# A change to a kernel

A Trainium2 kernel in Tile. Each change is traced through the code before it is run; then its result is given, and at the end why.

## The inputs

From the reference program:

~~~python
D_MODEL = 1024
BATCH = 1
SEQ = 256
DEPTH = 2
D_FF = 2816
NORM_EPS = 1e-6
FFN_RES_WEIGHT = 0.5
GM_WIDTH = 512
GM_GROUPS = 4
GM_CHUNK = 128
RET_HEADS = 4
RET_DK = 64
RET_DV = 128
RET_CHUNK = 128
NSA_HEADS = 8
NSA_KV = 2
NSA_REP = NSA_HEADS // NSA_KV
NSA_DH = 64
CMP_LEN = 32
CMP_STRIDE = 16
CMP_HIDDEN = 128
SLC_BLOCK = 64
N_SELECT = 16
WINDOW = 512
Q_BLOCK = 128
N_NSA_BRANCH = 3
N_MIXERS = 3
MIX_WIDTH = 512
IN_SPLITS = (GM_WIDTH, GM_WIDTH, RET_HEADS * RET_DK, RET_HEADS * RET_DK, RET_HEADS * RET_DV, RET_HEADS * RET_DV, NSA_HEADS * NSA_DH, 6 * NSA_KV * NSA_DH, N_NSA_BRANCH * NSA_HEADS)
D_IN = sum(IN_SPLITS)
BIG = 1e9
NEG = -1e30
kernel_name = 'hybrid_gmlp_retention_nsa_macaron'
_first_inputs = setup_inputs
_narrow_inputs = setup_inputs
~~~

The reference program's inputs, by name, type and shape:

~~~text
x: float32 [1, 256, 1024]
ffn1_norm: float32 [2, 1024]
ffn1_w1: float32 [2, 1024, 5632]
ffn1_w2: float32 [2, 2816, 1024]
mix_norm: float32 [2, 1024]
w_in: float32 [2, 1024, 3864]
gm_ln_g: float32 [2, 512]
gm_ln_b: float32 [2, 512]
gm_ws: float32 [2, 4, 128, 128]
gm_bs: float32 [2, 4, 128]
ret_gn_g: float32 [2, 512]
ret_gn_b: float32 [2, 512]
cmp_pos: float32 [2, 2, 32, 64]
cmp_w1: float32 [2, 2, 2048, 128]
cmp_w2: float32 [2, 2, 128, 64]
w_branch_out: float32 [2, 3, 512, 1024]
w_merge_gate: float32 [2, 1024, 3072]
b_merge_gate: float32 [2, 3072]
w_o: float32 [2, 1024, 1024]
ffn2_norm: float32 [2, 1024]
ffn2_w1: float32 [2, 1024, 5632]
ffn2_w2: float32 [2, 2816, 1024]
final_norm: float32 [1024]
~~~

## The kernel

This version passes the check below. Parts that the changes do not touch are left out, as marked.

~~~python
from contextlib import ExitStack
import concourse.bass as bass
import concourse.tile as tile
from concourse import mybir
from concourse._compat import with_exitstack
F32 = mybir.dt.float32
F32R = mybir.dt.float32r
AF = mybir.ActivationFunctionType
ALU = mybir.AluOpType
AX = mybir.AxisListType
L = 2
D = 1024
T = 256
FF = 2816
NJ = FF // 128
EPS = 1e-6
NEG = -1e30
GC = 0.7978845608028654
GS = 0.21145921592590802
# ... lines 20 to 27 stand in the diff
    tc: tile.TileContext,
    w: bass.AP,
    x: bass.AP,
    norms: bass.AP,
    gn: bass.AP,
# ... lines 33 to 45 left out
):
    nc = tc.nc
    PSUM = bass.MemoryType.PSUM
    const = ctx.enter_context(tc.tile_pool(name="const", bufs=1))
    ring = ctx.enter_context(tc.tile_pool(name="ring", bufs=1))
# ... lines 51 to 54 left out
    def nm(s):
        uid[0] += 1
        return f"{s}_{uid[0]}"
    def ctile(shape, src, eng, name, bufs=1):
        t = const.tile(shape, F32, tag=name, name=nm(name), bufs=bufs)
        eng.dma_start(t, src)
        return t
    def s4(dt=F32R):
        return act.tile([128, 4, 256], dt, tag="s4", name=nm("s4"), bufs=12)
    def x8(tag, dt=F32R):
        return act.tile([128, 8, 256], dt, tag=tag, name=nm(tag), bufs=2)
    def t2(tag="t2", bufs=TB):
        return act.tile([128, 512], F32, tag=tag, name=nm(tag), bufs=bufs)
    def small(n, tag="small", bufs=24):
        return act.tile([128, n], F32, tag=tag, name=nm(tag), bufs=bufs)
    def pmm():
        return ps.tile([128, 512], F32, tag="mm", name=nm("mm"), bufs=3)
    def psc():
        return ps.tile([128, 512], F32, tag="sc", name=nm("sc"), bufs=3)
    def pso():
        return ps.tile([128, 512], F32, tag="o", name=nm("o"), bufs=2)
    V = nc.vector
    S = nc.scalar
    G = nc.gpsimd
    clk = [0.0]
    sides = []
    def mm(o, lhsT, rhs, start, stop):
        nc.tensor.matmul(o, lhsT=lhsT, rhs=rhs, start=start, stop=stop)
        n = 1
        for d in rhs.shape[1:]:
            n *= d
        if lhsT.dtype == F32R:
            clk[0] += max(n / 2400.0, 0.107) + 0.0025
        else:
            clk[0] += max(4 * n / 2400.0, 0.214)
    def transpose(o, i):
        nc.tensor.transpose(o, i, ident)
        clk[0] += 0.109
# ... lines 93 to 105 left out
    def side(gen):
        sd = Side(gen)
        sides.append(sd)
        return sd
# ... lines 110 to 113 left out
    def finish(cond):
        while not cond():
            n = 0
            for sd in list(sides):
                if cond():
                    return
                if not sd.done and (not callable(sd.wake) or sd.wake()):
                    sd.step()
                    n += 1
            assert n
    woff = [0]
    def piece(kn, n, cuts=1, between=None):
        raw = ring.tile([128, SLOT], F32, tag="raw", name=nm("raw"), bufs=3)
        hi = ring.tile([128, SLOT], F32R, tag="hi", name=nm("hi"), bufs=4)
        lo = ring.tile([128, SLOT], F32R, tag="lo", name=nm("lo"), bufs=4)
        o, m = woff[0], kn * n
        woff[0] += 128 * m
        src = w[o:o + 128 * m].rearrange("(p f) -> p f", p=128)
        for c in range(cuts):
            if between:
                between(c)
            s_ = slice(c * m // cuts, (c + 1) * m // cuts)
            nc.sync.dma_start(raw[:, s_], src[:, s_])
            S.copy(hi[:, s_], raw[:, s_])
            V.tensor_tensor(out=lo[:, s_], in0=raw[:, s_], in1=hi[:, s_].bitcast(F32), op=ALU.subtract)
        h3 = hi[:, :m].rearrange("p (k n) -> p k n", n=n)
        l3 = lo[:, :m].rearrange("p (k n) -> p k n", n=n)
        return [(h3[:, k], l3[:, k]) for k in range(kn)]
    def mm_feat(o, wk, ak, first, last):
        n = len(wk)
        for i in range(n):
            wh, wl = wk[i]
            ah, al = ak[i]
            mm(o, lhsT=wh, rhs=ah, start=first and i == 0, stop=False)
            mm(o, lhsT=wh, rhs=al, start=False, stop=False)
            mm(o, lhsT=wl, rhs=ah, start=False, stop=last and i == n - 1)
            yield
    def mm_tok(o, wk, ak, half, first, last):
        n = len(wk)
        t = slice(half * 128, half * 128 + 128)
        for i in range(n):
            wh, wl = wk[i]
            ah, al = ak[i]
            mm(o, lhsT=ah[:, t], rhs=wh, start=first and i == 0, stop=False)
            mm(o, lhsT=ah[:, t], rhs=wl, start=False, stop=False)
            mm(o, lhsT=al[:, t], rhs=wh, start=False, stop=last and i == n - 1)
            yield
    C = {}
    g_norm = ctile([128, 7, 8], norms, nc.sync, "gnorm")
    xall = const.tile([128, 8, 256], F32, tag="x", name="x")
    xs = [xall[:, k] for k in range(8)]
    ones = const.tile([128, 128], F32, tag="ones", name="ones")
    G.memset(ones, 1.0)
# ... lines 167 to 176 stand in the diff
        if i < 6:
            st["h"], st["l"] = x8("xh"), x8("xl")
            st["a"] = [(st["h"][:, k], st["l"][:, k]) for k in range(8)]
        st["acc"] = act.tile([128, 256], F32, tag="acc", name=nm("acc"), bufs=2)
        return st
    def norm_tile(st, k):
        if st["i"] < 6:
            g = g_norm[:, st["i"], k:k + 1]
            S.activation(st["h"][:, k], xs[k], AF.Copy, scale=g)
            V.scalar_tensor_tensor(st["l"][:, k], xs[k], g, st["h"][:, k].bitcast(F32), op0=ALU.mult, op1=ALU.subtract)
        if st["n"] == 0:
            G.tensor_tensor(out=st["acc"], in0=xs[k], in1=xs[k], op=ALU.mult)
        else:
            q = act.tile([128, 256], F32, tag="sq", name=nm("sq"), bufs=1)
            G.tensor_tensor(out=q, in0=xs[k], in1=xs[k], op=ALU.mult)
            G.tensor_tensor(out=st["acc"], in0=st["acc"], in1=q, op=ALU.add)
        st["n"] += 1
    def norm_end(st, d0=4.0, d1=3.0):
# ... lines 195 to 201 left out
        G.tensor_tensor(out=r, in0=c, in1=mhalf[:, 0:2], op=ALU.pow)
# ... lines 203 to 208 left out
        R = act.tile([128, 256], F32, tag="R", name=nm("R"), bufs=2)
# ... lines 210 to 223 left out
        V.scalar_tensor_tensor(xv, p, 0.5, xv, op0=ALU.mult, op1=ALU.add)
        for k in range(d, d + n):
            norm_tile(nst, k)
    def ffn(st, nxt, first=False, at4=None):
        hs = []
        t4 = []
        def evac(j, p):
            R2 = st["R"][:, None, :].to_broadcast([128, 2, 256])
# ... lines 232 to 242 left out
        for j in range(NJ):
# ... lines 244 to 246 left out
            for half in range(2):
                if first and j == 0 and half == 0:
# ... lines 249 to 252 left out
                    wk = piece(8, 128, 4, xload)
                else:
                    wk = piece(8, 128)
# ... lines 256 to 260 left out
        for d in range(8):
# ... lines 262 to 265 left out
            for n in W2_SPLIT:
                wk = piece(n, 128)
                yield from mm_feat(o, wk, hs[k:k + n], k == 0, k + n == NJ)
                k += n
            if d >= 6:
                x_update(d, o, nst)
            elif d % 2:
                x_update(d - 1, p, nst)
# ... lines 274 to 280 stand in the diff
        V.scalar_tensor_tensor(o, q, 1.0, z, op0=ALU.add, op1=ALU.mult)
    def params(l):
        P = {}
        P["lng"] = ctile([128, 2, 512], lnp[l:l + 1].to_broadcast([128, 2, 512]), nc.sync, "lng")
        P["bsb"] = ctile([128, 4, 128], bs[l:l + 1].to_broadcast([128, 4, 128]), nc.sync, "bsb")
        P["wt"] = ctile([128, 4, 128], wst[:, l], nc.sync, "wt")
        P["w2c"] = ctile([128, 192], cw2[:, l], nc.sync, "w2c")
        P["pos"] = ctile([128, 2, 16], cpos[:, l], nc.sync, "pos")
        P["gnc"] = ctile([128, 2, 4], gn[:, l], nc.sync, "gnc")
        P["bm"] = ctile([128, 24], bmg[:, l], nc.sync, "bm")
        V.tensor_scalar(P["bm"], P["bm"], 0.5, None, op0=ALU.mult)
        for g in range(4):
            G.tensor_tensor(out=P["wt"][:, g], in0=P["wt"][:, g], in1=tri, op=ALU.mult)
        return P
    def mixer(l, st, nxt, P):
        a = st["a"]
        lng, bsb, wt, w2c, pos, gnc, bm = (P[k] for k in ("lng", "bsb", "wt", "w2c", "pos", "gnc", "bm"))
        alibi, decay, ccmp, vm = (C[k] for k in ("alibi", "decay", "ccmp", "vm"))
        c1 = []
        for i in range(2):
            for h in range(2):
# ... lines 302 to 337 stand in the diff
                nc.scalar.dma_start(dd[64:128, :, v, 0:255], c3[v * 64:v * 64 + 64, :, 1:256])
            for i in range(2):
                X = t2()
                X4 = X[:, 0:480].rearrange("p (k v n) -> p k v n", k=16, v=2)
                for v in range(2):
                    for hf in range(2):
                        V.tensor_tensor(out=X4[:, 8 * hf:8 * hf + 8, v],
                                        in0=dd[:, i, v, 16 * hf:16 * hf + 240].rearrange("p (n s) -> p s n", s=16)[:, 0:16:2],
                                        in1=pos[:, i, 8 * hf:8 * hf + 8, None].to_broadcast([128, 8, 15]), op=ALU.add)
                Xs.append(X4)
            for i in range(2):
                yield CMPD if i == 0 else 1.0
                p = psc()
                for k in range(16):
                    mm(p[:, 0:30], lhsT=c1[2 * i + k // 8][:, k % 8], rhs=Xs[i][:, k].rearrange("p v n -> p (v n)"), start=k == 0, stop=k == 15)
                h = small(64, "hid", 2)
                V.tensor_copy(h[:, 0:30], p[:, 0:30])
                gelu2(h[:, 0:30], h[:, 32:62], 30)
                hid.append(h[:, 32:62])
            for v in range(2):
                V.tensor_scalar(HX[:, :, v, 0:15], hid[1][:, None, v * 15:v * 15 + 15].to_broadcast([128, 4, 15]), 0.5, None, op0=ALU.mult)
# ... lines 359 to 479 stand in the diff
            AT = []
            for b in range(2):
                for jb in range(2):
                    ni = 256 - 128 * jb
                    p = psc()
                    p3 = p[:, 0:2 * ni].rearrange("p (h i) -> p h i", h=2)
                    mm(p3, lhsT=kTr[b][:, jb * 128:jb * 128 + 128], rhs=QZ[b][:, :, jb * 128:256], start=True, stop=True)
                    A3 = ATs[b].rearrange("p a b -> p (a b)")[:, 512 * jb:512 * jb + 2 * ni].rearrange("p (h i) -> p h i", h=2)
# ... lines 488 to 496 stand in the diff
                    for jb in range(it + 1):
                        mm(o[:, h * 128:h * 128 + 128], lhsT=AT[2 * (h // 2) + jb][:, h % 2, (it - jb) * 128:(it - jb) * 128 + 128],
                           rhs=vr[jb][:, h * 128:h * 128 + 128], start=jb == 0, stop=jb == it)
                stt = small(24, "bn", 2)
                mv = small(8)
# ... lines 502 to 515 left out
                ts_ = slice(it * 128, it * 128 + 128)
                for h in range(4):
                    hs = slice(h * 128, h * 128 + 128)
                    transpose(p[:, hs], yn[:, hs])
                for h in range(4):
                    hs = slice(h * 128, h * 128 + 128)
                    S.activation(y[:, hs], p[:, hs], AF.Identity, scale=gnc[:, 0, h:h + 1], bias=gnc[:, 1, h:h + 1])
                y3 = y.rearrange("p (h t) -> p h t", h=4)
# ... lines 524 to 530 stand in the diff
            for h in range(2):
                z = t2()
                V.tensor_scalar(z, pv[h], st["r"][:, h:h + 1], None, op0=ALU.mult)
                v2 = vls[:, 512 * h:512 * h + 512]
                gelu2(z, v2, 512)
                stt = small(6, "bn", 2)
                mv = small(2)
                V.bn_stats(stt, v2)
                V.bn_aggr(mv, stt)
                rs = small(2)
                V.tensor_scalar(rs[:, 0:1], mv[:, 1:2], 4 * EPS, None, op0=ALU.add)
                G.tensor_tensor(out=rs[:, 1:2], in0=rs[:, 0:1], in1=mhalf[:, 0:1], op=ALU.pow)
                V.tensor_scalar(v2, v2, mv[:, 0:1], rs[:, 1:2], op0=ALU.subtract, op1=ALU.mult)
                G.tensor_tensor(out=v2, in0=v2, in1=lng[:, 0], op=ALU.mult)
# ... lines 545 to 553 stand in the diff
            y = t2()
            V.tensor_tensor(out=y[:, 0:256].rearrange("p (n t) -> p n t", n=2), in0=q[:, 0:256].rearrange("p (n t) -> p n t", n=2),
                            in1=bsb[:, g:g + 1].to_broadcast([128, 2, 128]), op=ALU.add)
            V.scalar_tensor_tensor(y[:, 256:512], y[:, 0:256], 0.5, z, op0=ALU.mult, op1=ALU.mult)
            S.copy(yh[0][:, g], y[:, 256:512])
            V.tensor_tensor(out=yl[0][:, g], in0=y[:, 256:512], in1=yh[0][:, g].bitcast(F32), op=ALU.subtract)
            ev.add(f"ya{g}")
        side(compress())
        side(attention())
        side(retention())
        def feat(n, f):
            for j in range(0, n, 2):
                p = pmm()
                for i in range(2):
                    wk = piece(8, 128)
                    yield from mm_feat(p[:, i * 256:i * 256 + 256], wk, a, True, True)
                when_scaled(st, lambda j=j, p=p: f(j, p.rearrange("p (a b) -> p a b", a=2)))
        def R2():
            return st["R"][:, None, :].to_broadcast([128, 2, 256])
        def tok(nc_, n, f):
            pv = [pmm(), pmm()]
            for c in range(nc_):
                for hf in range(2):
                    wk = piece(4, n)
                    for h in range(2):
                        yield from mm_tok(pv[h][:, c * n:c * n + n], wk, a[4 * hf:4 * hf + 4], h, hf == 0, hf == 1)
            when_scaled(st, lambda: f(pv))
# ... lines 581 to 605 stand in the diff
            V.tensor_tensor(out=tb[:, 4:6], in0=o, in1=R2(), op=ALU.mult)
            ev.add("kr")
        def f_vr(pv):
            for h in range(2):
                V.tensor_scalar(vr[h], pv[h], st["r"][:, h:h + 1], None, op0=ALU.mult)
            ev.add("vr")
        def f_g(j, o):
            z, t = t2(), t2()
            V.tensor_tensor(out=z.rearrange("p (a b) -> p a b", a=2), in0=o, in1=R2(), op=ALU.mult)
            S.activation(t, z, AF.Tanh, scale=0.5)
            V.scalar_tensor_tensor(sg[:, j:j + 2].rearrange("p a b -> p (a b)"), t, 1.0, z, op0=ALU.add, op1=ALU.mult)
            if j == 2:
                ev.add("sg")
# ... lines 619 to 665 stand in the diff
                p = pmm()
            wk = piece(8, 128)
            o = p[:, d % 2 * 256:d % 2 * 256 + 256]
            yield from mm_feat(o, wk, [(mh[:, k], ml[:, k]) for k in range(8)], True, True)
# ... lines 670 to 683 left out
    st = norm_begin(0)
# ... lines 685 to 687 left out
    first = True
    for l in range(L):
        if l == 0:
# ... lines 691 to 694 left out
            def run():
                r = None
                n = 0
                while True:
# ... lines 699 to 702 left out
                    if n == 0:
                        nc.sync.dma_start(sq3, c_sq)
                        side(norm_end(st, 1.0, 3.0))
                    n += 1
                    run_sides()
            st = run()
        else:
            st = drive(ffn(st, 3 * l + 1, False, lambda: pr.__setitem__(0, params(l))))
# ... lines 711 to 716 stand in the diff
        nc.sync.dma_start(out[:, k], t[:, 0:256])
def _lay_out(inp):
    import numpy as np
    f = np.float32
    a = {k: np.ascontiguousarray(v) for k, v in inp.items()}
    parts = []
    def put(m, kn):
        n = m.shape[1]
        for k in range(0, m.shape[0], kn * 128):
            b = m[k:k + kn * 128].reshape(-1, 128, n)
            parts.append(b.transpose(1, 0, 2).reshape(-1))
# ... lines 728 to 733 left out
    def put_w1(m):
        for j in range(NJ):
            put(m[:, j * 128:(j + 1) * 128], 8)
            put(m[:, FF + j * 128:FF + (j + 1) * 128], 8)
    for l in range(L):
        put_w1(a["ffn1_w1"][l])
        put_w2(a["ffn1_w2"][l])
        wi = a["w_in"][l]
        kv = wi[:, 3072:3840].reshape(D, 6, 128)
        put(kv[:, 0], 8)
        put(kv[:, 1], 8)
        put(kv[:, 2], 8)
        put(kv[:, 4], 8)
        put(np.concatenate([kv[:, 3], kv[:, 5], wi[:, 3840:3864]], axis=1), 4)
        q = wi[:, 2560:3072].reshape(D, 2, 4, 64)
        for j in range(4):
            put(q[:, :, j].reshape(D, 128), 8)
        for c in range(2):
            put(wi[:, 512 + c * 256:768 + c * 256], 4)
        for c in range(4):
            put(wi[:, 1024 + c * 128:1152 + c * 128], 8)
        for c in range(2):
            put(wi[:, 1536 + c * 256:1792 + c * 256], 4)
        for c in range(4):
# ... lines 758 to 769 stand in the diff
        put_w2(a["ffn2_w2"][l])
    o = {}
    o["w"] = np.concatenate(parts)
    o["x"] = a["x"][0].T.reshape(8, 128, T).transpose(1, 0, 2)
    nr = [a[n][l] for l in range(L) for n in ("ffn1_norm", "mix_norm", "ffn2_norm")] + [a["final_norm"]]
    o["norms"] = np.stack(nr).reshape(7, 8, 128).transpose(2, 0, 1)
    o["gn"] = np.stack([a["ret_gn_g"], a["ret_gn_b"]], axis=1).reshape(L, 2, 4, 128).transpose(3, 0, 1, 2)
    o["bmg"] = a["b_merge_gate"].reshape(L, 24, 128).transpose(2, 0, 1)
# ... lines 778 to 780 left out
    o["cw1"] = a["cmp_w1"].reshape(L, 2, 2, 8, 128, 128).transpose(0, 1, 2, 4, 3, 5).reshape(L, 2, 2, 128, 4, 256)
    c2 = a["cmp_w2"]
    o["cw2"] = np.concatenate([c2[:, 0], c2[:, 0], c2[:, 1]], axis=2).transpose(1, 0, 2)
    o["cpos"] = a["cmp_pos"].reshape(L, 2, 16, 128).transpose(3, 0, 1, 2)
    p = np.arange(128)
    sq = np.zeros((128, 2, 128), f)
    sq[:, 0] = np.eye(128)
    sq[:, 1] = p[None, :] >= p[:, None]
# ... lines 789 to 798 stand in the diff
    o["c_decay"] = np.stack([np.where(df >= 0, np.exp(gam[h] * np.maximum(df, 0)) * 0.125, 0.0) for h in range(4)], axis=1).astype(f)
    cm = np.zeros((128, 2, 2, 4, 2, 16), f)
    for qt in range(2):
        dc = (qt * 128 + p[:, None] - (np.arange(16) * 16 + 31)[None, :]).astype(np.float64)
        ok = (dc >= 0) & (np.arange(16) < 15)[None, :]
        for j in range(4):
# ... lines 805 to 813 stand in the diff
    import numpy as np
    import concourse.bacc as bacc
    from concourse.bass_utils import run_bass_kernel_spmd
    laid = _lay_out(inputs)
    nc = bacc.Bacc("TRN2", target_bir_lowering=False, num_devices=1)
    arrays, args = {}, []
    for name in _ORDER:
        v = laid[name]
        arrays[f"in_{name}_dram"] = v
        args.append(nc.dram_tensor(f"in_{name}_dram", v.shape, mybir.dt.from_np(v.dtype), kind="ExternalInput").ap())
    args.append(nc.dram_tensor("out_0_dram", (128, 8, T), F32, kind="ExternalOutput").ap())
# ... lines 825 to 829 left out
~~~

## The check

Each version is built for the chip and then run in the instruction-level simulator with its race detector on. The run must end, and the outputs must be finite and agree with the reference within bounds. A version can fail by a data race, a semaphore race, a deadlock, NaN or inf, wrong values, a read of memory that it has not written, or a refusal by the build. The simulator fills memory that was never written with NaN and refuses most reads of bytes that still belong to an earlier tile. Tile gives a tile its slot at its first write; tiles of one tag take their slots in the order in which the code first writes them, while other ready work may be reordered; a deadlock over slots is found when the kernel is built.

## Change 1, to the kernel above

~~~diff
--- before.py
+++ after.py
@@ -20,8 +20,10 @@
 W2_SPLIT = (8, 8, 6)
 SLOT = 1120
 TB = 6
-GAP = 5.0
 CMPD = 9.0
+G_S = 3.6
+G_T = 2.2
+CLK = [0]
 @with_exitstack
 def tile_hybrid_block(
     ctx: ExitStack,
@@ -167,10 +169,15 @@
     mhalf = const.tile([128, 4], F32, tag="mhalf", name="mhalf")
     G.memset(mhalf, -0.5)
     ident = None
+    BF = mybir.dt.bfloat16
     def load_consts():
-        C["alibi"] = ctile([128, 4, 2, 256], c_alibi, nc.sync, "alibi")
+        C["alibi"] = const.tile([128, 8, 256], BF, tag="alibi", name="alibi")
+        for i in range(2):
+            tmp = s4(F32)
+            nc.sync.dma_start(tmp, c_alibi[:, 4 * i:4 * i + 4])
+            G.tensor_copy(C["alibi"][:, 4 * i:4 * i + 4], tmp)
         C["decay"] = ctile([128, 4, 256], c_decay, nc.sync, "decay")
-        C["ccmp"] = ctile([128, 2, 2, 128], c_cmp, nc.sync, "ccmp")
+        C["ccmp"] = ctile([128, 2, 2, 4, 2, 16], c_cmp, nc.sync, "ccmp")
         C["vm"] = ctile([128, 8], c_vm, nc.sync, "vm")
     def norm_begin(i):
         st = {"i": i, "n": 0, "q": []}
@@ -274,7 +281,7 @@
         side(norm_end(nst))
         return nst
     def gelu2(z, o, n):
-        q = t2("gq", 2)[:, :n]
+        q = t2()[:, :n]
         S.activation(q, z, AF.Square, scale=GS)
         V.scalar_tensor_tensor(q, q, 1.0, z, op0=ALU.add, op1=ALU.mult)
         S.activation(q, q, AF.Tanh, scale=GC)
@@ -302,36 +309,49 @@
                 t = s4(F32)
                 G.dma_start(t, cw1[l, i, h])
                 c1.append(t.rearrange("p a b -> p (a b)").rearrange("p (k n) -> p k n", n=128))
-        ta = x8("xh", F32)
+        QS = x8("xh").rearrange("p (g j) t -> p g j t", g=2)
         tb = x8("xl", F32)
-        qT = [ta[:, j] for j in range(4)]
-        KZa = ta[:, 4:8].rearrange("p (b v) t -> p b v t", b=2)
         QZa = tb[:, 0:4].rearrange("p (b v) t -> p b v t", b=2)
-        KZ = [KZa[:, b] for b in range(2)]
         QZ = [QZa[:, b] for b in range(2)]
         kTr = [tb[:, 4], tb[:, 5]]
         vr = [tb[:, 6:8].rearrange("p a b -> p (a b)"), t2("vr2", 1)]
-        for z in KZ + QZ:
+        for z in QZ:
             G.memset(z[0:64, 1], 0.0)
             G.memset(z[64:128, 0], 0.0)
-        KC = act.tile([128, 2, 16], F32, tag="kc", name=nm("kc"), bufs=1)
-        G.memset(KC, 0.0)
+        dd = s4(F32).rearrange("p (i v) t -> p i v t", i=2)
+        ATs = [s4(F32), s4(F32)]
+        sg = s4(F32)
+        vls = s4(F32).rearrange("p a b -> p (a b)")
+        gus = s4(F32).rearrange("p a b -> p (a b)")
+        VZ = [s4().rearrange("p a b -> p (a b)").rearrange("p (k b c d) -> p k b c d", k=2, b=2, c=4) for _ in range(2)]
+        for z in VZ:
+            G.memset(z[:, :, :, 1:3], 0.0)
+        KS = [act.tile([128, 2, 528], F32R, tag=f"ks{i}", name=nm("ks"), bufs=1) for i in range(2)]
+        for z in KS:
+            G.memset(z[:, :, 0:16], 0.0)
         HX = act.tile([128, 4, 2, 16], F32, tag="hx", name=nm("hx"), bufs=1)
         G.memset(HX, 0.0)
-        VC = t2("vc", 1)
-        sg = s4(F32)
-        ATs = [s4(F32), s4(F32)]
-        vls = s4(F32).rearrange("p a b -> p (a b)")
-        yh, yl = {}, {}
+        VC = t2("vc", 1).rearrange("p (j c) -> p j c", j=4)
+        yh, yl, ms = {}, {}, []
         ev = set()
         def has(*names):
             return lambda: all(n in ev for n in names)
+        def mirror(t, lo, hi):
+            f = t.bitcast(F32)
+            nc.scalar.dma_start(f[64:128, 0, lo:hi], f[0:64, 0, lo:hi])
+            nc.scalar.dma_start(f[0:64, 1, lo:hi], f[64:128, 1, lo:hi])
+        def split_k(src, lo, hi):
+            for v in range(2):
+                s_ = slice(v * 64, v * 64 + 64)
+                S.copy(KS[0][s_, v, lo:hi], src(v)[s_])
+                V.tensor_tensor(out=KS[1][s_, v, lo:hi], in0=src(v)[s_], in1=KS[0][s_, v, lo:hi].bitcast(F32), op=ALU.subtract)
+            for t in KS:
+                mirror(t, lo, hi)
         cT = t2()
         def compress():
             hid = []
             Xs = []
             yield has("cT")
-            dd = s4(F32).rearrange("p (i v) t -> p i v t", i=2)
             c3 = cT.rearrange("p (i t) -> p i t", i=2)
             for v in range(2):
                 nc.scalar.dma_start(dd[0:64, :, v], c3[v * 64:v * 64 + 64])
@@ -359,121 +379,119 @@
             yield 5.0
             p = psc()
             mm(p[:, 0:30], lhsT=w2c[:, 0:128], rhs=hid[0], start=True, stop=True)
-            for v in range(2):
-                V.tensor_scalar(KC[v * 64:v * 64 + 64, v, 0:15], p[v * 64:v * 64 + 64, v * 15:v * 15 + 15], 0.5, None, op0=ALU.mult)
+            kc = small(32, "hid", 2)
+            V.tensor_scalar(kc[:, 0:30], p[:, 0:30], 0.5, None, op0=ALU.mult)
+            split_k(lambda v: kc[:, v * 15:v * 15 + 15], 0, 15)
             p = psc()
             mm(p[:, 0:64], lhsT=HX.rearrange("p j g n -> p (j g n)"), rhs=w2c[:, 128:192], start=True, stop=True)
-            V.tensor_tensor(out=VC.rearrange("p (h d) -> p h d", d=64), in0=p[:, None, 0:64].to_broadcast([128, 8, 64]),
+            V.tensor_tensor(out=VC.rearrange("p j (g d) -> p (j g) d", d=64), in0=p[:, None, 0:64].to_broadcast([128, 8, 64]),
                             in1=vm[:, :, None].to_broadcast([128, 8, 64]), op=ALU.mult)
             ev.add("cmp")
-        vs, gate = [], []
-        def coef(sums, qt, br):
-            c = small(8)
-            V.reciprocal(c, sums)
-            V.tensor_tensor(out=c, in0=c, in1=gate[qt][:, :, br], op=ALU.mult)
-            return c
-        def weigh(o, c, Y, first):
-            o3 = o.rearrange("p (h d) -> p h d", d=64)
-            cb = c[:, :, None].to_broadcast([128, 8, 64])
-            if first:
-                V.tensor_tensor(out=Y.rearrange("p (h d) -> p h d", d=64), in0=o3, in1=cb, op=ALU.mult)
-            else:
-                t = t2()
-                V.tensor_tensor(out=t.rearrange("p (h d) -> p h d", d=64), in0=o3, in1=cb, op=ALU.mult)
-                G.tensor_tensor(out=Y, in0=Y, in1=t, op=ALU.add)
-        def attn(qt):
+        gate = []
+        os, scs = {}, {}
+        def unit(qt, g):
             qs = slice(qt * 128, qt * 128 + 128)
             nk = 128 * (qt + 1)
-            Y = t2("Y", 1)
-            if 2 not in yh:
-                yh[2], yl[2] = s4(), s4()
-            p = psc()
+            if g == 0:
+                scs[qt] = act.tile([128, 128], F32, tag="scc", name=nm("scc"), bufs=2)
+            sc4 = scs[qt].rearrange("p (j g n) -> p j g n", j=4, g=2)
+            Ps = []
             for j in range(4):
-                mm(p[:, j * 32:j * 32 + 32], lhsT=qT[j][:, qs], rhs=KC.rearrange("p g n -> p (g n)"), start=True, stop=True)
-            sc = act.tile([128, 256], F32, tag="scc", name=nm("scc"), bufs=1)
-            s3 = sc[:, 0:128].rearrange("p (h n) -> p h n", n=16)
-            V.tensor_tensor(out=sc[:, 0:128], in0=p[:, 0:128], in1=ccmp[:, 0, qt], op=ALU.add)
+                q_ = QS[:, g, j, qs]
+                if qt == 0:
+                    p = psc()
+                    for i in range(2):
+                        mm(p[:, 0:288].rearrange("p (b n) -> p b n", b=2), lhsT=q_, rhs=KS[i][:, g, 0:512].rearrange("p (b n) -> p b n", b=2)[:, :, 0:144],
+                           start=i == 0, stop=i == 1)
+                    sv = [p[:, 16:144], p[:, 160:288]]
+                else:
+                    p, p2 = psc(), psc()
+                    for i in range(2):
+                        mm(p[:, 0:272], lhsT=q_, rhs=KS[i][:, g, 0:272], start=i == 0, stop=i == 1)
+                    for i in range(2):
+                        mm(p2[:, 0:256], lhsT=q_, rhs=KS[i][:, g, 272:528], start=i == 0, stop=i == 1)
+                    sv = [p[:, 16:272], p2[:, 0:256]]
+                Pt = act.tile([128, 2, 256], F32, tag="P", name=nm("P"), bufs=5)
+                mx = small(2)
+                sm = small(2)
+                for b in range(2):
+                    V.tensor_tensor_reduce(out=Pt[:, b, 0:nk], in0=sv[b], in1=alibi[:, g * 4 + j, 256 - nk:256], scale=1.0,
+                                           scalar=-3e38, op0=ALU.add, op1=ALU.max, accum_out=mx[:, b:b + 1])
+                V.tensor_tensor(out=sc4[:, j, g], in0=p[:, 0:16], in1=ccmp[:, 0, qt, j, g], op=ALU.add)
+                V.tensor_scalar(mx, mx, -1.0, None, op0=ALU.mult)
+                for b in range(2):
+                    S.activation(Pt[:, b, 0:nk], Pt[:, b, 0:nk], AF.Exp, bias=mx[:, b:b + 1], accum_out=sm[:, b:b + 1])
+                cf = small(2)
+                V.reciprocal(cf, sm)
+                V.tensor_tensor(out=cf, in0=cf, in1=gate[qt][:, g * 4 + j, 1:3], op=ALU.mult)
+                V.tensor_scalar(Pt[:, 0, 0:nk], Pt[:, 0, 0:nk], cf[:, 0:1], None, op0=ALU.mult)
+                S.activation(Pt[:, 1, 0:nk], Pt[:, 1, 0:nk], AF.Copy, scale=cf[:, 1:2])
+                Ps.append(Pt)
+                yield G_S
+            ev.add(f"s{qt}{g}")
+            yield 2.5
+            if g == 0:
+                os[qt] = pso()
+            o = os[qt]
+            banks = [(b, kb) for b in range(2) for kb in range(qt + 1)]
+            PT = {}
+            def pv(n):
+                b, kb = banks[n]
+                ph, pl = PT.pop(n)
+                vh, vl_ = (VZ[i][:, kb, b, 2 * g:2 * g + 2].rearrange("p c d -> p (c d)") for i in range(2))
+                mm(o, lhsT=vh, rhs=ph, start=g == 0 and n == 0, stop=False)
+                mm(o, lhsT=vl_, rhs=ph, start=False, stop=False)
+                mm(o, lhsT=vh, rhs=pl, start=False, stop=False)
+            for n, (b, kb) in enumerate(banks):
+                pt = psc()
+                for j in range(4):
+                    transpose(pt[:, j * 128:j * 128 + 128], Ps[j][:, b, kb * 128:kb * 128 + 128])
+                ph = act.tile([128, 512], F32R, tag="ph", name=nm("ph"), bufs=2)
+                pl = act.tile([128, 512], F32R, tag="pl", name=nm("pl"), bufs=1)
+                S.copy(ph, pt)
+                V.tensor_tensor(out=pl, in0=pt, in1=ph.bitcast(F32), op=ALU.subtract)
+                PT[n] = (ph, pl)
+                yield G_T
+                pv(n)
+            ev.add(f"u{qt}{g}")
+        def cmp_branch(qt):
+            yield has(f"s{qt}0", f"s{qt}1")
+            sc = scs[qt]
+            s3 = sc.rearrange("p (h n) -> p h n", n=16)
             mx = small(8)
             V.tensor_reduce(out=mx, in_=s3, axis=AX.X, op=ALU.max)
             V.tensor_tensor(out=s3, in0=s3, in1=mx[:, :, None].to_broadcast([128, 8, 16]), op=ALU.subtract)
-            S.activation(sc[:, 0:128], sc[:, 0:128], AF.Exp)
-            V.tensor_tensor(out=sc[:, 0:128], in0=sc[:, 0:128], in1=ccmp[:, 1, qt], op=ALU.mult)
-            smc = small(8)
-            V.tensor_reduce(out=smc.rearrange("p (g j) -> p j g", g=2), in_=sc[:, 0:128].rearrange("p (j g n) -> p j g n", j=4, g=2), axis=AX.X, op=ALU.add)
-            V.tensor_scalar(smc, smc, 1e-30, None, op0=ALU.max)
-            cc = coef(smc, qt, 0)
-            def cmp_tail():
-                p = psc()
-                transpose(p[:, 0:128], sc[:, 0:128])
-                S.copy(sc[:, 128:256], p[:, 0:128])
-                yield 2.5
-                o = pso()
-                mm(o, lhsT=sc[:, 128:256], rhs=VC, start=True, stop=True)
-                weigh(o, cc, Y, True)
-            def scores(b, j, sm):
-                p = psc()
-                p3 = p[:, 0:2 * nk].rearrange("p (g n) -> p g n", g=2)
-                mm(p3, lhsT=qT[j][:, qs], rhs=KZ[b][:, :, 0:nk], start=True, stop=True)
-                Pt = act.tile([128, 2, 256], F32, tag="P", name=nm("P"), bufs=3)
-                mx = small(2)
-                for g in range(2):
-                    V.tensor_tensor_reduce(out=Pt[:, g, 0:nk], in0=p3[:, g], in1=alibi[:, j, g, 256 - nk:256], scale=1.0,
-                                           scalar=-3e38, op0=ALU.add, op1=ALU.max, accum_out=mx[:, g:g + 1])
-                V.tensor_scalar(mx, mx, -1.0, None, op0=ALU.mult)
-                for g in range(2):
-                    h = g * 4 + j
-                    S.activation(Pt[:, g, 0:nk], Pt[:, g, 0:nk], AF.Exp, bias=mx[:, g:g + 1], accum_out=sm[:, h:h + 1])
-                return Pt
-            def turn(Pt):
-                pt = psc()
-                for kb in range(qt + 1):
-                    for g in range(2):
-                        transpose(pt[:, (kb * 2 + g) * 128:(kb * 2 + g) * 128 + 128], Pt[:, g, kb * 128:kb * 128 + 128])
-                PT = t2("PT", 2)
-                S.copy(PT[:, 0:2 * nk], pt[:, 0:2 * nk])
-                return PT
-            def pv(o, PT, b, j):
-                for g in range(2):
-                    h = g * 4 + j
-                    for kb in range(qt + 1):
-                        mm(o[:, h * 64:h * 64 + 64], lhsT=PT[:, (kb * 2 + g) * 128:(kb * 2 + g) * 128 + 128],
-                           rhs=vs[kb][:, b * 128 + g * 64:b * 128 + g * 64 + 64], start=kb == 0, stop=kb == qt)
-            items = [(b, j) for b in range(2) for j in range(4)]
-            sm = [small(8, "sums", 4), small(8, "sums", 4)]
-            Ps, PTs, os = {}, {}, {}
-            gap = GAP
-            for s_ in range(len(items) + 2):
-                if s_ < 8:
-                    b, j = items[s_]
-                    Ps[s_] = scores(b, j, sm[b])
-                    yield gap / 3
-                if 0 <= s_ - 1 < 8:
-                    PTs[s_ - 1] = turn(Ps.pop(s_ - 1))
-                    yield gap / 3
-                if s_ == 0:
-                    yield 1.0
-                    yield from cmp_tail()
-                if 0 <= s_ - 2 < 8:
-                    b, j = items[s_ - 2]
-                    if j == 0:
-                        os[b] = pso()
-                    pv(os[b], PTs.pop(s_ - 2), b, j)
-                    if j == 3:
-                        weigh(os[b], coef(sm[b], qt, 1 + b), Y, False)
-                    yield gap / 3
-            yield 3.0
+            S.activation(sc, sc, AF.Exp)
+            V.tensor_tensor(out=sc, in0=sc, in1=ccmp[:, 1, qt].rearrange("p j g n -> p (j g n)"), op=ALU.mult)
+            sm = small(8)
+            V.tensor_reduce(out=sm, in_=s3, axis=AX.X, op=ALU.add)
+            V.tensor_scalar(sm, sm, 1e-30, None, op0=ALU.max)
+            V.reciprocal(sm, sm)
+            V.tensor_tensor(out=sm.rearrange("p (j g) -> p g j", g=2), in0=sm.rearrange("p (j g) -> p g j", g=2),
+                            in1=gate[qt][:, :, 0].rearrange("p (g j) -> p g j", g=2), op=ALU.mult)
+            V.tensor_tensor(out=s3, in0=s3, in1=sm[:, :, None].to_broadcast([128, 8, 16]), op=ALU.mult)
+            yield 5.0
             p = psc()
-            for c in range(4):
-                transpose(p[:, c * 128:c * 128 + 128], Y[:, c * 128:c * 128 + 128])
-            p3 = p.rearrange("p (c t) -> p c t", c=4)
-            S.copy(yh[2][:, :, qs], p3)
-            V.tensor_tensor(out=yl[2][:, :, qs], in0=p3, in1=yh[2][:, :, qs].bitcast(F32), op=ALU.subtract)
+            transpose(p[:, 0:128], sc)
+            ct = act.tile([128, 128], F32, tag="sct", name=nm("sct"), bufs=1)
+            S.copy(ct, p[:, 0:128])
+            yield has(f"u{qt}0", f"u{qt}1", "yalloc")
+            o = os[qt]
+            for j in range(4):
+                mm(o[:, j * 128:j * 128 + 128], lhsT=VC[:, j], rhs=ct, start=False, stop=j == 3)
+            qs = slice(qt * 128, qt * 128 + 128)
+            o3 = o.rearrange("p (j t) -> p j t", j=4)
+            S.copy(yh[2][:, :, qs], o3)
+            V.tensor_tensor(out=yl[2][:, :, qs], in0=o3, in1=yh[2][:, :, qs].bitcast(F32), op=ALU.subtract)
+            ev.add(f"yc{qt}")
         def attention():
             yield has("cmp", "q", "kz", "v")
-            yield 2.0
-            yield from attn(0)
-            yield from attn(1)
-            ev.add("yc")
+            yield 4.0
+            for qt in range(2):
+                for g in range(2):
+                    side(unit(qt, g))
+                    yield has(f"s{qt}{g}")
+                side(cmp_branch(qt))
         def retention():
             yield has("qr", "kr")
             yield 2.0
@@ -488,9 +506,10 @@
                     V.tensor_tensor(out=A3, in0=p3, in1=decay[:, 2 * b:2 * b + 2, 0:ni], op=ALU.mult)
                     AT.append(A3)
                     yield 2.5
-            yield has("vr", "sg")
+            yield has("vr", "sg", "cmp")
             yield 1.0
-            yh[1], yl[1] = s4(), s4()
+            for k in (1, 0):
+                yh[k], yl[k] = s4(), s4()
             for it in range(2):
                 o = pso()
                 for h in range(4):
@@ -524,7 +543,9 @@
                 V.tensor_tensor(out=y3, in0=y3, in1=sg[:, :, ts_], op=ALU.mult)
                 S.activation(yh[1][:, :, ts_], y3, AF.Copy, scale=0.5)
                 V.scalar_tensor_tensor(yl[1][:, :, ts_], y3, 0.5, yh[1][:, :, ts_].bitcast(F32), op0=ALU.mult, op1=ALU.subtract)
-            ev.add("yb")
+            ms.extend([s4(F32), s4(F32)])
+            yh[2], yl[2] = s4(), s4()
+            ev.update(("yb", "yalloc"))
         u2 = {}
         vl = []
         def gv_evac(pv):
@@ -545,9 +566,8 @@
                 G.tensor_tensor(out=v2, in0=v2, in1=lng[:, 1], op=ALU.add)
                 vl.append(v2)
         def gmlp(g, z):
+            yield lambda: 0 in yh
             yield 2.5
-            if 0 not in yh:
-                yh[0], yl[0] = s4(), s4()
             q = psc()
             for n in range(2):
                 mm(q[:, n * 128:n * 128 + 128], lhsT=vl[n][:, g * 128:g * 128 + 128], rhs=wt[:, g], start=True, stop=True)
@@ -581,25 +601,43 @@
         def f_c(i, o):
             V.tensor_tensor(out=cT.rearrange("p (a b) -> p a b", a=2), in0=o, in1=R2(), op=ALU.mult)
             ev.add("cT")
-        def f_split(dst, done):
-            def f(j, o):
-                for v in range(2):
-                    s_ = slice(v * 64, v * 64 + 64)
-                    V.tensor_tensor(out=dst[s_, :, v], in0=o[s_], in1=R2()[s_], op=ALU.mult)
-                ev.add(done)
-            return f
+        def f_qr(j, o):
+            for v in range(2):
+                s_ = slice(v * 64, v * 64 + 64)
+                V.tensor_tensor(out=QZa[s_, :, v], in0=o[s_], in1=R2()[s_], op=ALU.mult)
+            ev.add("qr")
+        def f_k(j, o):
+            kf = t2()
+            V.tensor_tensor(out=kf.rearrange("p (a b) -> p a b", a=2), in0=o, in1=R2(), op=ALU.mult)
+            split_k(lambda v: kf, 16, 528)
+            ev.add("kz")
         def f_v(pv):
             for h in range(2):
-                t = act.tile([128, 280], F32, tag="vs", name=nm("vs"), bufs=2)
-                V.tensor_scalar(t, pv[h][:, 0:280], st["r"][:, h:h + 1], None, op0=ALU.mult)
-                vs.append(t)
-                gt = t[:, 256:280]
-                S.activation(gt, gt, AF.Tanh, scale=0.5)
+                t = t2()
+                V.tensor_scalar(t[:, 0:280], pv[h][:, 0:280], st["r"][:, h:h + 1], None, op0=ALU.mult)
+                t4 = t[:, 0:256].rearrange("p (b c d) -> p b c d", b=2, c=2)
+                for b in range(2):
+                    S.copy(VZ[0][:, h, b, 0:4:3], t4[:, b])
+                    V.tensor_tensor(out=VZ[1][:, h, b, 0:4:3], in0=t4[:, b], in1=VZ[0][:, h, b, 0:4:3].bitcast(F32), op=ALU.subtract)
+                gt = small(24, "gate", 2)
+                S.activation(gt, t[:, 256:280], AF.Tanh, scale=0.5)
                 V.tensor_scalar(gt, gt, 0.5, 0.5, op0=ALU.mult, op1=ALU.add)
                 gate.append(gt.rearrange("p (h b) -> p h b", b=3))
             ev.add("v")
         def f_q(j, o):
-            V.scalar_tensor_tensor(ta[:, j:j + 2], o, 0.125, R2(), op0=ALU.mult, op1=ALU.mult)
+            qf = t2()
+            q3 = qf.rearrange("p (a b) -> p a b", a=2)
+            V.scalar_tensor_tensor(q3, o, 0.125, R2(), op0=ALU.mult, op1=ALU.mult)
+            ql = act.tile([128, 2, 256], F32, tag="ql", name=nm("ql"), bufs=1)
+            for v in range(2):
+                s_ = slice(v * 64, v * 64 + 64)
+                S.copy(QS[s_, v, j:j + 2], q3[s_])
+                V.tensor_tensor(out=ql[s_], in0=q3[s_], in1=QS[s_, v, j:j + 2].bitcast(F32), op=ALU.subtract)
+            qh = act.tile([128, 2, 256], F32R, tag="qlr", name=nm("qlr"), bufs=1)
+            S.copy(qh, ql)
+            f = QS.bitcast(F32)
+            nc.scalar.dma_start(f[64:128, 0, j:j + 2], qh.bitcast(F32)[0:64])
+            nc.scalar.dma_start(f[0:64, 1, j:j + 2], qh.bitcast(F32)[64:128])
             if j == 2:
                 ev.add("q")
         def f_kr(b, o):
@@ -619,47 +657,86 @@
         def f_u(g, o):
             z = t2()
             V.tensor_tensor(out=z.rearrange("p (a b) -> p a b", a=2), in0=o, in1=R2(), op=ALU.mult)
-            gu = t2("gu", 2)
+            gu = gus[:, 256 * g:256 * g + 512]
             gelu2(z, gu, 512)
             side(gmlp(g, gu[:, 0:256]))
             side(gmlp(g + 1, gu[:, 256:512]))
         yield from feat(2, f_c)
-        yield from feat(2, f_split(KZa, "kz"))
+        yield from feat(2, f_k)
         yield from tok(1, 280, f_v)
         yield from feat(4, f_q)
         yield from tok(2, 256, gv_evac)
-        yield from feat(2, f_split(QZa, "qr"))
+        yield from feat(2, f_qr)
         yield from feat(2, f_kr)
         yield from tok(2, 256, f_vr)
         yield from feat(4, f_g)
         yield from feat(4, f_u)
-        gts = []
-        def f_gate(i, o):
-            if i == 0:
-                finish(has("yb", "ya0", "ya1", "ya2", "ya3"))
-            if i % 4 == 0:
-                gts.append(s4(F32))
-            V.tensor_tensor(out=gts[-1][:, i % 4:i % 4 + 2], in0=o, in1=R2(), op=ALU.mult)
-            for k in range(i, i + 2):
-                gt = gts[-1][:, k % 4]
-                S.activation(gt, gt, AF.Tanh, scale=0.5, bias=bm[:, k:k + 1])
-        yield from feat(24, f_gate)
-        finish(has("yb", "yc", "ya0", "ya1", "ya2", "ya3"))
-        mh, ml = x8("xh"), x8("xl")
+        def gates(idx):
+            p = pmm()
+            for n, i in enumerate(idx):
+                wk = piece(8, 128)
+                yield from mm_feat(p[:, n * 256:n * 256 + 256], wk, a, True, True)
+            t = t2("tg", 2)
+            V.tensor_tensor(out=t.rearrange("p (a b) -> p a b", a=2), in0=p.rearrange("p (a b) -> p a b", a=2), in1=R2(), op=ALU.mult)
+            for n, i in enumerate(idx):
+                h = t[:, n * 256:n * 256 + 256]
+                S.activation(h, h, AF.Tanh, scale=0.5, bias=bm[:, i:i + 1])
+            return t
+        def outs(pairs, wks):
+            p = pmm()
+            for n, (b, d) in enumerate(pairs):
+                yield from mm_feat(p[:, n * 256:n * 256 + 256], wks[n], [(yh[b][:, k], yl[b][:, k]) for k in range(4)], True, True)
+            return p
+        finish(has("yb"))
+        mv_ = [m.rearrange("p a b -> p (a b)") for m in ms]
+        t_prev = yield from gates((0, 8))
         for d in range(8):
-            wk = piece(8, 128) + piece(4, 128)
-            m = t2()
-            for b in range(3):
-                p = pmm()
-                yield from mm_feat(p[:, 0:256], wk[4 * b:4 * b + 4], [(yh[b][:, k], yl[b][:, k]) for k in range(4)], True, True)
-                gt = gts[(8 * b + d) // 4][:, d % 4]
-                if b == 0:
-                    V.scalar_tensor_tensor(m[:, 0:256], gt, 1.0, p[:, 0:256], op0=ALU.add, op1=ALU.mult)
-                else:
-                    V.scalar_tensor_tensor(m[:, 256:512], gt, 1.0, p[:, 0:256], op0=ALU.add, op1=ALU.mult)
-                    G.tensor_tensor(out=m[:, 0:256], in0=m[:, 0:256], in1=m[:, 256:512], op=ALU.add)
-            S.copy(mh[:, d], m[:, 0:256])
-            V.tensor_tensor(out=ml[:, d], in0=m[:, 0:256], in1=mh[:, d].bitcast(F32), op=ALU.subtract)
+            if d < 7:
+                t_next = yield from gates((d + 1, d + 9))
+            if d == 0:
+                finish(has("ya0", "ya1", "ya2", "ya3"))
+            wk = piece(8, 128)
+            p = yield from outs(((0, d), (1, d)), (wk[0:4], wk[4:8]))
+            u = t2()
+            V.scalar_tensor_tensor(u, t_prev, 1.0, p, op0=ALU.add, op1=ALU.mult)
+            G.tensor_tensor(out=ms[d // 4][:, d % 4], in0=u[:, 0:256], in1=u[:, 256:512], op=ALU.add)
+            t_prev = t_next
+        t_prev = yield from gates((16, 17))
+        mx_ = {}
+        def split_mix(d, n):
+            src = mv_[d // 4][:, d % 4 * 256:(d % 4 + n) * 256]
+            h = mx_["h"][:, d:d + n].rearrange("p a b -> p (a b)")
+            S.copy(h, src)
+            V.tensor_tensor(out=mx_["l"][:, d:d + n].rearrange("p a b -> p (a b)"), in0=src, in1=h.bitcast(F32), op=ALU.subtract)
+        for d in range(0, 8, 2):
+            if d < 6:
+                t_next = yield from gates((d + 18, d + 19))
+            if d == 4:
+                mx_["h"], mx_["l"] = x8("xh"), x8("xl")
+                split_mix(0, 2)
+                split_mix(2, 2)
+            if d == 0:
+                finish(has("yc0", "yc1"))
+            wk = piece(8, 128)
+            if d < 6:
+                p = yield from outs(((2, d), (2, d + 1)), (wk[0:4], wk[4:8]))
+                dst = mv_[d // 4][:, d % 4 * 256:d % 4 * 256 + 512]
+                u = t2()
+                V.scalar_tensor_tensor(u, t_prev, 1.0, p, op0=ALU.add, op1=ALU.mult)
+                G.tensor_tensor(out=dst, in0=dst, in1=u, op=ALU.add)
+                if d == 4:
+                    split_mix(4, 2)
+            else:
+                u = t2()
+                for n in range(2):
+                    p = yield from outs(((2, d + n),), (wk[4 * n:4 * n + 4],))
+                    h = u[:, n * 256:n * 256 + 256]
+                    V.scalar_tensor_tensor(h, t_prev[:, n * 256:n * 256 + 256], 1.0, p[:, 0:256], op0=ALU.add, op1=ALU.mult)
+                    dst = ms[1][:, 2 + n]
+                    V.tensor_tensor(out=dst, in0=dst, in1=h, op=ALU.add)
+                    split_mix(d + n, 1)
+            t_prev = t_next
+        mh, ml = mx_["h"], mx_["l"]
         nst = norm_begin(nxt)
         for d in range(8):
             if d % 2 == 0 or d == 7:
@@ -711,6 +788,7 @@
         st = drive(mixer(l, st, 3 * l + 2, pr[0]))
         st = drive(ffn(st, 3 * l + 3))
     finish(scaled(st))
+    CLK[0] = clk[0]
     for k in range(8):
         t = t2()
         V.scalar_tensor_tensor(t[:, 0:256], xs[k], g_norm[:, 6, k:k + 1], st["R"], op0=ALU.mult, op1=ALU.mult)
@@ -758,12 +836,25 @@
             put(wi[:, 2048 + c * 128:2176 + c * 128], 8)
         for c in range(4):
             put(wi[:, c * 128:c * 128 + 128], 8)
-        for c in range(24):
+        bo = a["w_branch_out"][l]
+        bo_ab = bo[0:2].reshape(1024, D)
+        bo_c = bo[2].reshape(2, 4, 64, D).transpose(1, 0, 2, 3).reshape(512, D)
+        def put_gate(c):
             put(a["w_merge_gate"][l][:, c * 128:c * 128 + 128], 8)
-        bo = a["w_branch_out"][l].reshape(1536, D)
+        put_gate(0)
+        put_gate(8)
         for d in range(8):
-            put(bo[0:1024, d * 128:d * 128 + 128], 8)
-            put(bo[1024:1536, d * 128:d * 128 + 128], 4)
+            if d < 7:
+                put_gate(d + 1)
+                put_gate(d + 9)
+            put(bo_ab[:, d * 128:d * 128 + 128], 8)
+        put_gate(16)
+        put_gate(17)
+        for d in range(0, 8, 2):
+            if d < 6:
+                put_gate(d + 18)
+                put_gate(d + 19)
+            put(np.concatenate([bo_c[:, d * 128:d * 128 + 128], bo_c[:, d * 128 + 128:d * 128 + 256]], axis=0), 8)
         for d in range(8):
             put(a["w_o"][l][:, d * 128:d * 128 + 128], 8)
         put_w1(a["ffn2_w1"][l])
@@ -789,10 +880,10 @@
     o["c_sq"] = sq
     slope = (2.0 ** -(np.arange(8) + 1.0)).reshape(2, 4)
     dist = (128 + p[:, None] - np.arange(256)[None, :]).astype(np.float64)
-    al = np.zeros((128, 4, 2, 256), f)
+    al = np.zeros((128, 8, 256), f)
     for j in range(4):
         for g in range(2):
-            al[:, j, g] = np.where(dist >= 0, -slope[g, j] * dist, NEG)
+            al[:, g * 4 + j] = np.where(dist >= 0, -slope[g, j] * dist, NEG)
     o["c_alibi"] = al
     gam = np.log((1.0 - 2.0 ** (-5.0 - np.arange(4, dtype=f))).astype(f)).astype(np.float64)
     df = (np.arange(256)[None, :] - p[:, None]).astype(np.float64)
@@ -805,9 +896,9 @@
             for g in range(2):
                 cm[:, 0, qt, j, g] = np.where(ok, -slope[g, j] * dc, NEG)
                 cm[:, 1, qt, j, g] = ok
-    o["c_cmp"] = cm.reshape(128, 2, 2, 128)
+    o["c_cmp"] = cm
     jj, gg = p // 32, p // 16 % 2
-    o["c_vm"] = (np.arange(8)[None, :] == (gg * 4 + jj)[:, None]).astype(f)
+    o["c_vm"] = (np.arange(8)[None, :] == (jj * 2 + gg)[:, None]).astype(f)
     return {k: np.ascontiguousarray(v) for k, v in o.items()}
 _ORDER = ["w", "x", "norms", "gn", "bmg", "lnp", "bs", "wst", "cw1", "cw2", "cpos", "c_sq", "c_alibi", "c_decay", "c_cmp", "c_vm"]
 def kernel(**inputs):
~~~

### Trace

1. Hunks, in order.
   - Constants: `GAP` goes; `G_S`, `G_T`, `CLK` arrive.
   - `load_consts`: `alibi` becomes bf16 `[128, 8, 256]`, staged through `s4(F32)`; `ccmp` gets six dims.
   - `gelu2`: tag `gq` goes, the scratch is `t2()`.
   - Mixer head: `QS` in `xh`; `VZ` in `s4`; new `KS` (`ks0`, `ks1`); `gus` in `s4`; `kc`, `KZ` go.
   - Compress and attention: `unit` and `cmp_branch`; tags `P` (5), `ph`, `pl`, `scc` (2), `sct`; `Y`, `PT`, `sums` go; PSUM `sc` and `o`.
   - Retention and gmlp: `yh`/`yl`/`ms` allocation moves behind `cmp`, ahead of `yalloc`.
   - Evacuations: `ql`, `qlr`, `gate` added; `vs` goes; `gu` moves into `gus`.
   - Merge: `gates`, `outs`, tag `tg`; `_lay_out` reorders weights, `c_alibi`, `c_vm`, and drops the reshape of `c_cmp`.

2. Alibi. Does bf16 lose value? The entries are `-slope * dist` with a power-of-two slope and dist at most 255, so eight significant bits suffice. The masked NEG only has to stay very negative. The index `g * 4 + j` matches `al[:, g * 4 + j]`. Closed.

3. QS contents. For `v=0` the copy fills partitions 0-63 of g=0, and the DMA fills 64-127 of g=0 from `qh[0:64]`; `v=1` is the reverse. Over j=0,2 all four j are written. Each group therefore holds the high part in its own half and the low part in the other. `mirror` puts the same K rows in both halves, so the two matmuls give (qh+ql)(kh+kl). The DMAs bitcast both sides to F32, so they do not hit the cast limit that the Trainium skill's DMA page gives for float32r. Closed.

4. KS columns. Columns 0:15 come from `kc`, column 15 keeps the memset, and 16:528 come from `kf`. For qt=0, the view `(b n)` with n=256 cut at 144 gives columns 0:144 and 256:400. Then `p[:, 16:144]` is bank 0 tokens 0..127, and `p[:, 160:288]` is columns 272:400, bank 1 tokens 0..127. For qt=1, 272 and 256 columns fit one PSUM bank each. Units start after `cmp`, `q`, `kz`, `v`. Closed.

5. VZ and VC. `s4` has 1024 elements = 2·2·4·64. `0:4:3` fills c=0 and c=3, and the memset fills 1:3, so g=0 reads (v0, 0) and g=1 reads (0, v1). VC's row selector `jj * 2 + gg` matches score rows in (j, g, n) order. Closed.

6. PSUM accumulation in `os[qt]`. Only `g == 0 and n == 0` starts, over all 512 columns. Could unit 1 accumulate first? Unit 1 begins after `s{qt}0` and makes four score steps before its first `pv`; unit 0 needs two steps. Later groups, including the four cmp matmuls, use `start=False`, so no bits are cleared halfway. Closed.

7. Slots of tag `o` (2 bufs). `os[0]` is held until `cmp_branch(0)` copies it into `yh[2]`, which waits for `yalloc`, added after both retention trips. Can `os[0]` and `os[1]` both be held before retention's `pso()`? `yh[2]` must follow `yh[1]` within tag `s4`, so that order would be a cycle. Rough clock: attention starts near 38.6; score steps take about 4 each; `os[1]` is first written near 93. `sg` arrives near 87 and retention's first `pso()` near 89. The first trip comes in time. The second depends on yields in lines 502 to 515, which are left out, so it stays open as a risk.

8. Slots of `s4` (12). Four c1, two VZ, dd, two ATs, sg, vls, gus make 12. `y1` and `y0` take c1's four after `cmp`; `ms` and `y2` take dd, ATs and sg after retention. The count fits.

9. Weight order. `gates((0, 8))`, then the pair d+1, d+9 before each output piece, then 16, 17 and d+18, d+19, agree with `put_gate`. `bo_c` reordered to (j, g, d) matches output partitions (g d) and chunk j. `tg` holds t_prev and t_next, two slots. The third `xh` follows the last gates, since d=4 emits 22 and 23 first. Closed.

10. SBUF change per partition, in bytes.
   - Added: KS 2·(2·528·4) = 8448; P two more slots 4096; ph 4096 and pl 2048; ql and qlr 4096; tg 4096; sct 512; gate 192. Sum 27584.
   - Removed: alibi 4096; gq 4096; Y 2048; PT 4096; vs 2240; gu 4096; kc 128; sums 128. Sum 20928. The old `scc` slot was 1024, and two of 512 equal it.
   - Net growth 6656.

11. Is there room for 6656? Total after the change, from printed tags only.
   - Ring: raw 3, hi 4, lo 4 slots of 1120·4 = 4480: 49280.
   - s4 49152; xh and xl 32768; x 8192; t2 6·2048 = 12288. Running total 151680.
   - Constants: alibi 4096, decay 4096, ccmp 2048, lng 4096, bsb 2048, wt 2048, w2c 768, squares about 1024, ones 512, gnorm 224, the small ones about 304. Sum about 21264; running total 172944.
   - vr2 and vc 4096; hx 512; KS 8448; P 10240; ph and pl 6144; ql and qlr 4096; tg 4096; scc and sct 1536; acc 2048; sq 1024; R 2048; hid, gate, bn, small about 1664. Sum 45952.
   - Total about 218896 bytes.

12. The limit. The Trainium skill's SBUF page gives 224 KiB active and about 208 KiB usable after the descriptor scratch. The total is about 5900 above it. Does the same count admit the passing code? 218896 − 6656 = 212240, which is only some hundreds of bytes under. The count therefore agrees with the earlier pass and leaves no room for 6656. Left-out lines can only add tags. Dropping the uncertain squares entry (1024) still leaves an excess of about 4900. Closing pools frees no space for other tags here: the visible pools are entered on `ctx` for the whole kernel.

13. Weighing. The addressing, the accumulation and the weight order close. The slot cycle over `o` is possible but rests on unseen yields. The space total exceeds the usable partition on every schedule and is met first, when pools are laid out. The forecast is a refusal by the build for lack of SBUF space. The doubt is the exact size of the usable limit.

Verdict before the run: the build refuses it (chance of passing: 27 in 100).

### Result

The version was refused by the build.

~~~text
AssertionError: memset: ap has dtype dt.float32r, which MEMSET cannot write (the compiler back end fails NEFF generation with NCC_IXCG864, an ISA check); memset a float32 bitcast of the access pattern instead, ap.bitcast(dt.float32), which fills it with the constant's float32 bits (a float32r matmul truncates the low 12 mantissa bits of whatever the tile holds)
  line 917, in kernel: tile_hybrid_block(tc, *args)
  line 788, in tile_hybrid_block: st = drive(mixer(l, st, 3 * l + 2, pr[0]))
  line 756, in drive: next(gen)
  line 328, in mixer: G.memset(z[:, :, :, 1:3], 0.0)
~~~

## Trying a fix

The message refuses a `memset` whose access pattern has dtype float32r, at line 328, `G.memset(z[:, :, :, 1:3], 0.0)`. There `z` runs over `VZ`, and `s4()` without an argument takes `dt=F32R`, so the rearranged view is float32r. The change set this off by building `VZ` that way and clearing its middle columns. The build stopped while the mixer was traced, with no question of order or slots. The same slip stands a few lines below: `KS` is declared `F32R` and `G.memset(z[:, :, 0:16], 0.0)` clears its head. `QZ` and `HX` are F32, so their memsets are legal. A repair has to write the same zero bits through a float32 view of both; changing the tiles to F32 would instead alter the matmul operands.

~~~diff
--- before.py
+++ after.py
@@ -326,8 +326,8 @@
         VZ = [s4().rearrange("p a b -> p (a b)").rearrange("p (k b c d) -> p k b c d", k=2, b=2, c=4) for _ in range(2)]
         for z in VZ:
-            G.memset(z[:, :, :, 1:3], 0.0)
+            G.memset(z[:, :, :, 1:3].bitcast(F32), 0.0)
         KS = [act.tile([128, 2, 528], F32R, tag=f"ks{i}", name=nm("ks"), bufs=1) for i in range(2)]
         for z in KS:
-            G.memset(z[:, :, 0:16], 0.0)
+            G.memset(z[:, :, 0:16].bitcast(F32), 0.0)
         HX = act.tile([128, 4, 2, 16], F32, tag="hx", name=nm("hx"), bufs=1)
         G.memset(HX, 0.0)
~~~

Both memsets now name float32, as the message asks, and zero has the same bits in either dtype, so the matmuls read exact zeros. The patch adds no tile and no instruction. The main doubt is what the early stop hid: the trace counts 218896 bytes against about 208 KiB, and the slots of `o` and `s4` rest partly on left-out lines. Those may bring a second refusal, so the odds are near even. Chance of passing: 54 in 100.

The patched version was refused by the build.

~~~text
ValueError: Not enough space for pool "act" with 137.0625 kb per partition, max_allocated=0 in MemoryType.SB. There was 130.9375 kb per partition left
  Pool allocated at kernel.py:53
  line 917, in kernel: tile_hybrid_block(tc, *args)
~~~

### A second try, on top of the first

The run shows the first fault gone and a space fault, found at trace step 12, that it hid. Pool `act` wants 137.0625 kb and 130.9375 kb is left: 6.125 kb, or 6272 bytes, too much per partition. The added `KS`, `P`, `ph`, `pl`, `ql`, `qlr` and `tg` outgrow the removed tags. A repair has to free that much: one `raw` slot gives 4480 bytes and one `P` slot 2048, together 6528. A unit holds four `P` tiles until its last transposes. The next unit's scores would then keep `sc` banks while waiting for `P`, and could block those transposes, so each unit now waits for the earlier unit's `u` event. The units of `qt` 1 also wait for `yalloc`, which removes the `o` cycle of step 7.

~~~diff
--- before.py
+++ after.py
@@ -126,5 +126,5 @@
     woff = [0]
     def piece(kn, n, cuts=1, between=None):
-        raw = ring.tile([128, SLOT], F32, tag="raw", name=nm("raw"), bufs=3)
+        raw = ring.tile([128, SLOT], F32, tag="raw", name=nm("raw"), bufs=2)
         hi = ring.tile([128, SLOT], F32R, tag="hi", name=nm("hi"), bufs=4)
         lo = ring.tile([128, SLOT], F32R, tag="lo", name=nm("lo"), bufs=4)
@@ -412,5 +412,5 @@
                         mm(p2[:, 0:256], lhsT=q_, rhs=KS[i][:, g, 272:528], start=i == 0, stop=i == 1)
                     sv = [p[:, 16:272], p2[:, 0:256]]
-                Pt = act.tile([128, 2, 256], F32, tag="P", name=nm("P"), bufs=5)
+                Pt = act.tile([128, 2, 256], F32, tag="P", name=nm("P"), bufs=4)
                 mx = small(2)
                 sm = small(2)
@@ -489,7 +489,9 @@
             yield 4.0
             for qt in range(2):
+                if qt:
+                    yield has("yalloc")
                 for g in range(2):
                     side(unit(qt, g))
-                    yield has(f"s{qt}{g}")
+                    yield has(f"u{qt}{g}")
                 side(cmp_branch(qt))
         def retention():
~~~

The freed 6528 bytes exceed the missing 6272 by 256, provided that no SBUF pool follows `act`. Two `raw` slots only delay loads, and four `P` slots serve one unit at a time. Retention reaches `yalloc` without attention, so the new wait can end, and `finish` still drives both branches to `yc1`. Left are slot orders in unprinted lines and values that no run has yet compared. Chance of passing: 66 in 100.

The patched version passed the check.

The patch cures both refusals for the check; no chip has run it. No run tested the waits on `u` or on `yalloc` alone, so the run does not show that they are needed. In the order of the code they put each unit after the one before it, and the units of `qt` 1 after retention, where the change had let them interleave. Whether the `o` cycle of step 7 would have come about without the wait on `yalloc` depends on left-out yields, and no run showed a deadlock. The `raw` slot lies in `ring`, so it leaves `act` more room without shrinking it.

## Why change 1 failed

The dtype rule comes from the first message: MEMSET may not write float32r, while a float32 view takes the same zero bits. Before the change the printed memsets of the mixer head wrote F32 tiles (`KZ`, `QZ`, `KC`, `HX`).

The second rule is that all the SBUF pools open at the same time must together fit the partition; the Trainium skill's SBUF page gives about 208 KiB usable. By step 10's count the change adds 6656 bytes per partition to a kernel that fitted, and the build found 6272 bytes too many.

On a chip. The build refuses this version, so no program exists and nothing reaches a chip.

The trace in hindsight. Steps 10 to 13 found a real fault, but the second to be met. Step 12's excess of about 5900 bytes lies close to what the build reported after the first try. Step 13 is false in "is met first, when pools are laid out": the memset assertion came earlier, while `mixer` was traced.

Step 5 passed the deciding line with "the memset fills 1:3", and step 4 passed its twin with "column 15 keeps the memset"; neither tested the operand's dtype. Step 7's doubt over tag `o` rested on left-out lines and stays open, since the patched version adds waits there.

To carry over. When a change adds float32r tiles or turns tiles into float32r, check the dtype of the access pattern at every memset on them; the builder refuses a float32r MEMSET and wants a float32 bitcast. A refusal during tracing can hide one over space, so a counted excess still has to be mended.
